# A change to a kernel

A Trainium2 kernel in Tile for eight cores. Each change is traced through the code before it is run; then its result is given, and at the end why.

## The inputs

From the reference program:

~~~python
D_MODEL = 1024
BATCH = 1
SEQ = 512
DEPTH = 1
CHUNK = 64
N_META = 16
D_CONV = D_MODEL // 4
CONV_WIDTH = 31
N_Q_HEADS = 8
N_KV_HEADS = 2
HEAD_DIM = 64
D_ATTN = N_Q_HEADS * HEAD_DIM
D_KV = N_KV_HEADS * HEAD_DIM
WINDOW = 128
N_PREV_CHUNKS = WINDOW // CHUNK - 1
N_HGRN_HEADS = 4
HGRN_DIM = 64
D_HGRN = N_HGRN_HEADS * HGRN_DIM
D_MIX = D_CONV + D_ATTN + D_HGRN
IN_SPLITS = (2 * D_CONV, D_ATTN, D_KV, D_KV, D_HGRN, D_HGRN, D_HGRN, D_HGRN)
D_IN_PROJ = 2 * D_CONV + D_ATTN + 2 * D_KV + 4 * D_HGRN
N_GROUPS = 4
EXPERTS_PER_GROUP = 8
N_EXPERTS = N_GROUPS * EXPERTS_PER_GROUP
TOP_K = 2
D_EXPERT = D_MODEL // 4
EPS = 1e-6
kernel_name = "hymba_chunked_conv_swa_hgrn2_hmoe"
_drawn_inputs = setup_float32
def setup_float32(seed: int = 0) -> dict:
    key = jax.random.key(0)
    ks = jax.random.split(key, 24)
    def n(k, shape, scale):
        return scale * jax.random.normal(k, shape, jnp.float32)
    return {
        "x": n(ks[0], (BATCH, SEQ, D_MODEL), 1.0),
        "meta_tokens": n(ks[1], (N_META, D_MODEL), 1.0),
        "mix_norm": 1.0 + n(ks[2], (DEPTH, D_MODEL), 0.02),
        "w_in": n(ks[3], (DEPTH, D_MODEL, D_IN_PROJ), D_MODEL ** -0.5),
        "conv_dw_w": n(ks[4], (DEPTH, CONV_WIDTH, D_CONV), CONV_WIDTH ** -0.5),
        "conv_dw_b": n(ks[5], (DEPTH, D_CONV), 0.02),
        "conv_ln_g": 1.0 + n(ks[6], (DEPTH, D_CONV), 0.02),
        "conv_ln_b": n(ks[7], (DEPTH, D_CONV), 0.02),
        "attn_sinks": n(ks[8], (DEPTH, N_Q_HEADS), 0.5),
        "hgrn_lb_logits": n(ks[9], (DEPTH, D_HGRN), 0.5),
        "hgrn_norm_g": 1.0 + n(ks[10], (DEPTH, D_HGRN), 0.02),
        "w_out": n(ks[11], (DEPTH, D_MIX, D_MODEL), D_MIX ** -0.5),
        "ffn_norm": 1.0 + n(ks[12], (DEPTH, D_MODEL), 0.02),
        "w_router_group": n(ks[13], (DEPTH, D_MODEL, N_GROUPS), D_MODEL ** -0.5),
        "b_router_group": n(ks[14], (DEPTH, N_GROUPS), 0.01),
        "w_router_expert": n(ks[15], (DEPTH, D_MODEL, N_EXPERTS), D_MODEL ** -0.5),
        "b_router_expert": n(ks[16], (DEPTH, N_EXPERTS), 0.01),
        "w_exp_gate": n(ks[17], (DEPTH, N_EXPERTS, D_MODEL, D_EXPERT), D_MODEL ** -0.5),
        "w_exp_up": n(ks[18], (DEPTH, N_EXPERTS, D_MODEL, D_EXPERT), D_MODEL ** -0.5),
        "w_exp_down": n(ks[19], (DEPTH, N_EXPERTS, D_EXPERT, D_MODEL), D_EXPERT ** -0.5),
        "final_norm": 1.0 + n(ks[20], (D_MODEL,), 0.02),
    }
def setup_float32(seed=0):
    import zlib
    import numpy as np
    out = dict(_drawn_inputs(seed))
    spreads = {}
    factors = {'conv_ln_g': 9.369,
     'conv_ln_b': 3.949,
     'attn_sinks': 15.319,
     'hgrn_norm_g': 11.845,
     'b_router_group': 11.442,
     'b_router_expert': 12.745,
     'final_norm': 8.67,
     'ffn_norm': 2.673}
    for name, (base, spread) in spreads.items():
        noise = np.random.default_rng([zlib.crc32(name.encode()), seed]).standard_normal(out[name].shape)
        drawn = base * np.exp(spread * noise) if base else spread * noise
        out[name] = __import__('jax').numpy.asarray(drawn.astype(out[name].dtype))
    for name, factor in factors.items():
        out[name] = (out[name] * factor).astype(out[name].dtype)
    return out
def setup_inputs():
    return {k: jnp.asarray(v).astype(jnp.bfloat16) for k, v in setup_float32(0).items()}
~~~

## The kernel

This version passes the check below. Parts that the changes do not touch are left out, as marked.

~~~python
import numpy as np
import ml_dtypes
import concourse.tile as tile
import concourse.bass as bass
from concourse import mybir
BF = mybir.dt.bfloat16
F32 = mybir.dt.float32
F16 = mybir.dt.float16
I32 = mybir.dt.int32
U8 = mybir.dt.uint8
ALU = mybir.AluOpType
AF = mybir.ActivationFunctionType
AX = mybir.AxisListType
ET = mybir.EngineType
COMPUTE = {ET.PE, ET.DVE, ET.Activation, ET.Pool}
G8 = [list(range(8))]
EPS = 1e-6
C = 96
DBG = None
def input_shard_spec():
    return {}
def _consts():
    bf = ml_dtypes.bfloat16
    r = np.arange(128)
    ident = np.eye(128)
    iota1 = np.tile(np.arange(1, C + 1)[None], (128, 1))
    lt = (r[:, None] < r[None, :])
    i4 = np.tile(np.eye(32), (4, 1))
# ... lines 29 to 56 left out
def kernel(tc, ins, outs):
# ... lines 58 to 63 left out
    V, S, P, T = nc.vector, nc.scalar, nc.gpsimd, nc.tensor
    def dbg(name, ap):
        if DBG is not None:
            DBG(nc, name, ap)
    with tc.sbuf_pool(name="sb", bufs=1) as sb, tc.psum_pool(name="ps", bufs=1) as pp:
        shared = {"X": "s1", "fin0": "s1", "fin1": "s3", "xTb": "s1", "part": "s2", "whi": "s2", "XgT": "s3", "xt": "s3", "Yg": "s4", "wt": "s4", "Z0": "s5", "wlo": "s5",
                  "tg": "s6", "dist": "s6", "sgl": "s7", "sm": "s7", "jk": "s9", "sqj": "s9", "ovf": "wo", "wo": "wo"}
        def st(shape, dt, name):
            return sb.tile(shape, dt, name=name, tag=shared.get(name, name))
        def pb(name, n=512, dt=F32):
            return pp.tile([128, n], dt, name=name, tag="b", bufs=4)
        def ph(name):
            return pp.tile([128, 2, 512], F32, name=name, tag="h", bufs=2)
# ... lines 77 to 81 left out
        D_ = nc.sync.dma_start
# ... lines 83 to 86 left out
        S.dma_start(out=xt[0:16, 4, :], in_=ins["meta_tokens"][:, :])
        NCB = 128 * 3 + 32 + C + 64
        cb = st([128, NCB], BF, "cb")
        D_(out=cb[:], in_=cb_d[:, :])
        ident, lt, pqb, i4 = cb[:, 0:128], cb[:, 128:256], cb[:, 256:384], cb[:, 384:416]
        iota1 = cb[:, 416:416 + C]
# ... lines 93 to 99 left out
        def ldw(col0, n, start):
            D_(out=wt[:, :, col0:col0 + n], in_=w_in[0, :, bass.ds(start, n)].rearrange("(k p) c -> p k c", p=128))
# ... lines 102 to 126 left out
        cvb = st([64, 3, 256], BF, "cvb")
# ... lines 128 to 137 left out
        wgu = st([128, 4, 8, 512], BF, "wgu")
        wdn = st([128, 4, 2, 1024], BF, "wdn")
        def load_expert(g, after=None):
            if after is not None:
                P.tensor_copy(wgu[0:1, g, 0, 0:1], after)
                P.tensor_copy(wgu[0:1, g, 0, 256:257], after)
                P.tensor_copy(wdn[0:1, g, 0, 0:1], after)
            D_(out=wgu[:, g, :, 0:256], in_=ins["w_exp_gate"][0, bass.ds(pid + 8 * g, 1), :, :].rearrange("e (k p) f -> p (e k) f", p=128))
            D_(out=wgu[:, g, :, 256:512], in_=ins["w_exp_up"][0, bass.ds(pid + 8 * g, 1), :, :].rearrange("e (k p) f -> p (e k) f", p=128))
            D_(out=wdn[:, g], in_=ins["w_exp_down"][0, bass.ds(pid + 8 * g, 1), :, :].rearrange("e (k p) f -> p (e k) f", p=128))
# ... lines 148 to 166 left out
        negh = st([128, 5], F32, "negh")
# ... lines 168 to 179 left out
        D = st([128, 4, 32], F32, "D")
# ... lines 181 to 209 left out
        for a in (0, 1, 2, 3, 4):
            M = 128 if a < 4 else 16
# ... lines 212 to 219 left out
        def scale_w(c0, c1, l1, eng):
            for k in range(8):
                if eng is V:
                    V.tensor_scalar(whi[:, k, c0:c1], wt[:, k, c0:c1], gmix[:, k:k + 1], None, ALU.mult)
                else:
                    S.activation(whi[:, k, c0:c1], wt[:, k, c0:c1], AF.Copy, scale=gmix[:, k:k + 1])
            for k in range(8):
                V.scalar_tensor_tensor(wlo[:, k, c0:l1], wt[:, k, c0:l1], gmix[:, k:k + 1], whi[:, k, c0:l1], ALU.mult, ALU.subtract)
# ... lines 228 to 296 left out
        def small_level(li, kt, qt):
            pl = ph("pl")
            for H in range(2):
                hs = slice(64 * H, 64 * H + 64)
                for b2 in range(2):
                    for i in range(4):
                        c = b2 * 128 + i * 32
                        T.matmul(pl[32 * i:32 * i + 32, H, b2 * 32:b2 * 32 + 32], kt[hs, c:c + 32], qt[hs, c:c + 32], start=True, stop=True, tile_position=(64 * H, 32 * i))
            return lambda: V.copy_predicated(D[:].rearrange("p (h b) t -> p h (b t)", h=2), masks[:, li, :].rearrange("p (h t) -> p h t", h=2), pl[:, :, 0:64])
        def split(hi_, lo_, src):
            S.copy(hi_, src)
            V.tensor_sub(lo_, src, hi_)
# ... lines 309 to 315 left out
        Q, K = Qs[0][:], kk[:, 16:272]
        m, li = 1, 0
        while m <= 128:
# ... lines 319 to 322 left out
                    def diag():
                        for i in range(4):
                            bl = slice(32 * i, 32 * i + 32)
                            S.copy(ATh[bl, :, bl], D[bl, :, :])
                            P.tensor_sub(ATl[bl, :, bl], D[bl, :, :], ATh[bl, :, bl])
# ... lines 328 to 342 left out
                def store(m=m, pl=pl):
                    if m == 32:
                        for i in (0, 2):
                            r_, c_ = slice(32 * i, 32 * i + 32), slice(32 * i + 32, 32 * i + 64)
                            split(ATh[r_, :, c_].rearrange("p (h b) t -> p h b t", h=2), ATl[r_, :, c_].rearrange("p (h b) t -> p h b t", h=2),
                                  pl[r_, :, 0:64].rearrange("p h (b t) -> p h b t", b=2))
                    elif m == 64:
                        split(ATh[0:64, :, 64:128].rearrange("p (h b) t -> p h b t", h=2), ATl[0:64, :, 64:128].rearrange("p (h b) t -> p h b t", h=2),
                              pl[0:64, :, 0:128].rearrange("p h (b t) -> p h b t", b=2))
                    else:
                        split(E128[0][:], E128[1][:], pl[:, :, 0:128])
# ... lines 354 to 356 left out
            def vw(ap):
                return ap.rearrange("p (n h m) -> p n h m", h=2, m=m)
# ... lines 359 to 363 left out
            Q, K = Qn, Kn
# ... lines 365 to 405 left out
        V.tensor_sub(wrl[:], wrf[:], wrh[:])
        crecv = st([64, 8, 32], F32, "crecv")
        Ya = st([128, 4, 64], F16, "Ya")
        Yh = st([128, 4, 64], BF, "Yh")
        mixers = tc.collective(replica_groups=G8, shared_outs=[crecv[:], Ya[:], Yh[:]], sems=3)
        cc = mixers.__enter__()
        hC = st([128, 272], F32, "hC")
        chl = st([128, 2, 272], BF, "chl")
        for H in range(2):
            c0 = 0 if H == 0 else 16
            rows = slice(64 * H + 32, 64 * H + 64)
            S.activation(tC[rows, c0:], uC[64 * H:64 * H + 32, c0:], AF.Tanh)
            V.scalar_tensor_tensor(hC[rows, c0:], tC[rows, c0:], 1.0, uC[rows, c0:], ALU.add, ALU.mult)
            S.copy(chl[rows, 0, c0:], hC[rows, c0:])
            V.tensor_sub(chl[rows, 1, c0:], hC[rows, c0:], chl[rows, 0, c0:])
            for j in range(4):
                cp = (V.tensor_copy, V.tensor_copy, P.tensor_copy, S.copy)[j]
                d0 = (14 if H == 0 else 286) - j
                cp(Hs[32 * j:32 * j + 32, :, d0:d0 + 272 - c0], chl[rows, :, c0:])
        sk = st([128, 1], F32, "sk")
        V.tensor_copy(sk[:], sink_b[:])
        sink8 = st([128, 1], F32, "sink8")
        V.tensor_scalar(sink8[:], sk[:], 8.0, None, ALU.mult)
        S.activation(dist[:], dist[:], AF.Copy, scale=slope[:])
        pA = pb("pA")
        pAm = pb("pAm", 64)
        for k in range(8):
            T.matmul(pA[:], whi[:, k, 352:480], xTb[:, k, 16:528], start=(k == 0), stop=(k == 7))
        for k in range(8):
            T.matmul(pAm[:, 0:16], whi[:, k, 352:480], xTb[:, k, 0:16], start=(k == 0), stop=(k == 7))
        qa = st([64, 512], F16, "qa")
        ka = st([64, 528], F16, "ka")
        S.copy(qa[:], pA[0:64, :])
        V.tensor_mul(ka[:, 0:512], pA[64:128, :], rsF[64:128, 16:528])
        V.tensor_mul(ka[:, 512:528], pAm[64:128, 0:16], rsF[64:128, 0:16])
        cvf = st([64, 3, 256], F32, "cvf")
        P.tensor_copy(cvf[:, 0, :], cvb[:, 0, :])
        P.tensor_scalar(cvf[:, 1:3, :], cvb[:, 1:3, :], 0.5, None, ALU.mult)
        gg = st([128, 4, 32], F32, "gg")
        ug = st([128, 4, 32], F32, "ug")
        for a in (4, 0, 1, 2, 3):
            pv = pb("pv")
            M = 128 if a < 4 else 16
            c0 = 16 + a * 128 if a < 4 else 0
            for k in range(8):
                lv = xTb[:, k, c0:c0 + M]
                T.matmul(pv[0:M, 0:160], lv, whi[:, k, 192:352], start=(k == 0), stop=(k == 7), skip_group_check=True)
                if k < 7:
                    T.matmul(pv[0:M, 0:96], lv, wlo[:, k, 192:288], start=False, stop=False, skip_group_check=True)
                if k == 6:
                    T.matmul(pv[0:M, 0:96], xTb[:, 7, c0:c0 + M], wlo[:, 7, 192:288], start=False, stop=False, skip_group_check=True)
            S.activation(ivh[0:M, a, :], pv[0:M, 0:64], AF.Copy, scale=rst[0:M, a:a + 1])
            V.scalar_tensor_tensor(ivl[0:M, a, :], pv[0:M, 0:64], rst[0:M, a:a + 1], ivh[0:M, a, :], ALU.mult, ALU.subtract)
            S.activation(vb[0:M, a, :], pv[0:M, 96:160], AF.Copy, scale=rst[0:M, a:a + 1])
            if a < 4:
                S.activation(ug[:, a, :], pv[:, 64:96], AF.Copy, scale=rsth[:, a:a + 1])
        S.activation(gg[:], ug[:], AF.Tanh)
        V.scalar_tensor_tensor(gg[:], gg[:], 1.0, ug[:], ALU.add, ALU.mult)
        V.tensor_tensor(gg[:], gg[:], ngb[:].unsqueeze(1).to_broadcast([128, 4, 32]), ALU.mult)
        mx = st([128, 4], F32, "mx")
        sm = st([128, 4, 208], F32, "sm")
        for j in range(4):
            sp = pb("sp", 208)
# ... lines 469 to 472 left out
            T.matmul(sp[:, c0:192], qa[:, j * 128:(j + 1) * 128], ka[:, lo_k:128 * j + 128], start=True, stop=True)
            T.matmul(sp[:, 192:208], qa[:, j * 128:(j + 1) * 128], ka[:, 512:528], start=True, stop=True)
            V.scalar_tensor_tensor(sm[:, j, :], sp[:, 0:208], rst[:, j:j + 1], dist[:, j, :], ALU.mult, ALU.add)
            V.tensor_reduce(mx[:, j:j + 1], sm[:, j, :], AX.X, ALU.max)
            V.tensor_scalar(mx[:, j:j + 1], mx[:, j:j + 1], sink8[:], -0.125, ALU.max, ALU.mult)
        pr = st([128, 4, 208], F16, "pr")
        den = st([128, 4], F32, "den")
        esk = st([128, 4], F32, "esk")
        rden = st([128, 4], F32, "rden")
        pcv = pb("pcv")
        csend = st([128, 4, 32], F32, "csend")
        z = st([64, 256], F32, "z")
        bst = st([64, 6], F32, "bst")
        mv = st([64, 2], F32, "mv")
        rv = st([64, 1], F32, "rv")
        ez = st([64, 256], F32, "ez")
        zb = st([64, 2, 256], BF, "zb")
        Yc = st([128, 4, 64], BF, "Yc")
        osq = st([128, 256], F32, "osq")
# ... lines 492 to 496 left out
        asend = st([64, 512], F16, "asend")
        with tc.manual_schedule(engines=COMPUTE):
            for b in range(4):
                i = 0
                for h in range(2):
                    for m in range(8):
                        lv = Hs[:, h, 4 * m + 128 * b:4 * m + 128 * b + 128]
                        T.matmul(pcv[:, b * 32:b * 32 + 32], lv, cwd[:, m, :], start=(i == 0), stop=(i == 15))
                        i += 1
            for j in range(4):
                S.activation(pr[:, j, :], sm[:, j, :], AF.Exp, bias=mx[:, j:j + 1], scale=0.125, accum_out=den[:, j:j + 1])
            S.copy(csend[:].rearrange("p b c -> p (b c)"), pcv[:, 0:128])
            inc_c = cc.remote_dma_broadcast_einops(crecv[:], csend[:], remote_sem=cc.sems[0], rearrange="R (S p) b c -> S (b p) R c", sizes=dict(b=4))
            oh = pb("oh")
            for tb in range(4):
                sl = slice(tb * 64, tb * 64 + 64)
                ops = []
                def three(h_, l_, c_):
                    ops.extend([(h_, ivh[:, c_, :]), (h_, ivl[:, c_, :]), (l_, ivh[:, c_, :])])
                three(ATh[:, tb, :], ATl[:, tb, :], tb)
                three(EMh[:, tb * 128:(tb + 1) * 128], EMl[:, tb * 128:(tb + 1) * 128], 4)
                if tb % 2 == 1:
                    three(E128[0][:, tb // 2, :], E128[1][:, tb // 2, :], tb - 1)
                if tb >= 2:
                    for s in range(2):
                        three(E256[0][:, s, (tb - 2) * 128:(tb - 1) * 128], E256[1][:, s, (tb - 2) * 128:(tb - 1) * 128], s)
                for i, (l_, r_) in enumerate(ops):
                    T.matmul(oh[:, sl], l_, r_, start=(i == 0), stop=(i == len(ops) - 1))
            S.activation(osq[:], oh[:, 0:256], AF.Square)
            S.activation(esk[:], mx[:], AF.Exp, bias=sk[:])
            cc.wait_inc(cc.sems[0], inc_c, acquire=[crecv[:]])
            V.tensor_add(z[:], crecv[:].rearrange("p r c -> p (r c)"), cvf[:, 0, :])
            V.bn_stats(bst[:], z[:])
            V.bn_aggr(mv[:], bst[:])
            V.tensor_scalar(rv[:], mv[:, 1:2], EPS, None, ALU.add)
            P.tensor_tensor(rv[:], rv[:], negh[0:64, 0:1], ALU.pow)
            V.tensor_add(den[:], den[:], esk[:])
            V.reciprocal(rden[:], den[:])
            for j in range(4):
                if j < 2:
                    V.tensor_scalar(pr[:, j, :], pr[:, j, :], rden[:, j:j + 1], None, ALU.mult)
                else:
                    S.activation(pr[:, j, :], pr[:, j, :], AF.Copy, scale=rden[:, j:j + 1])
            V.tensor_reduce(hr[:], osq[:].rearrange("p (b e) -> p b e", b=4), AX.X, ALU.add)
            V.tensor_scalar(hr[:], hr[:], 1.0 / 64, EPS, ALU.mult, ALU.add)
            P.tensor_tensor(hr[:], hr[:], negh[:, 0:4], ALU.pow)
            pT = pb("pT", 512, F16)
            pT2 = pb("pT2", 512, F16)
            for j in range(4):
                T.transpose(pT[:, j * 128:(j + 1) * 128], pr[:, j, 64:192], identh)
            for j in range(1, 4):
                T.transpose(pT2[64:128, j * 128:(j + 1) * 128], pr[:, j, 0:64], identh, tile_position=(0, 64))
            for j in range(4):
                T.transpose(pT2[0:16, j * 128:(j + 1) * 128], pr[:, j, 192:208], identh, tile_position=(0, 0))
            S.copy(pTs[:], pT[:])
            V.tensor_scalar(z[:], z[:], mv[:, 0:1], rv[:], ALU.subtract, ALU.mult)
            V.tensor_mul(z[:], z[:], cvf[:, 1, :])
            V.tensor_add(z[:], z[:], cvf[:, 2, :])
            S.activation(ez[:], z[:], AF.Tanh)
            V.tensor_copy(pTp[64:128, 128:512], pT2[64:128, 128:512])
            V.tensor_copy(pTm[0:16, :], pT2[0:16, :])
# ... lines 558 to 565 left out
            V.tensor_tensor(yh[:], gg[:], oh[:, 0:256].rearrange("p (b e) -> p b e", b=4)[:, :, 0:32], ALU.mult)
            S.copy(yb[:, :, 0, :], yh[:])
            V.tensor_sub(yb[:, :, 1, :], yh[:], yb[:, :, 0, :])
            pyt = pb("pyt", 512, BF)
            for tb in range(4):
                T.transpose(pyt[0:64, tb * 128:(tb + 1) * 128], yb[:, tb].rearrange("p h e -> p (h e)"), ident)
            S.copy(asend[:].rearrange("c (s b p) -> c b s p", s=8, b=4), po[0:64, :].rearrange("c (b s p) -> c b s p", b=4, s=8))
            inc_a = cc.remote_dma_broadcast_einops(Ya[:], asend[:], remote_sem=cc.sems[1], rearrange="R (c p) (S t) -> S (R p) c t", sizes=dict(c=4, t=64))
            V.scalar_tensor_tensor(z[:], ez[:], 1.0, z[:], ALU.add, ALU.mult)
            V.tensor_copy(hsend[:].rearrange("c (s b p) -> c b s p", s=8, b=4), pyt[0:64, :].rearrange("c (b s p) -> c b s p", b=4, s=8))
            inc_h = cc.remote_dma_broadcast_einops(Yh[:], hsend[:], remote_sem=cc.sems[2], rearrange="R (c p) (S t) -> S (R p) c t", sizes=dict(c=4, t=64))
            S.copy(zb[:, 0, :], z[:])
            V.tensor_sub(zb[:, 1, :], z[:], zb[:, 0, :])
            pct = pb("pct", 256, BF)
            for h_ in range(2):
                for k in range(2):
                    T.transpose(pct[:, (h_ * 2 + k) * 64:(h_ * 2 + k + 1) * 64], zb[:, h_, k * 128:(k + 1) * 128], ident[0:64, 0:64])
            V.tensor_copy(Yc[:].rearrange("p c t -> p (c t)"), pct[:])
        dbg("asend", asend[:])
        dbg("yh", yh[:].rearrange("p b e -> p (b e)"))
        dbg("Yc", Yc[:].rearrange("p c t -> p (c t)"))
        cc.wait_inc(cc.sems[1], inc_a, acquire=[Ya[:]])
        cc.wait_inc(cc.sems[2], inc_h, acquire=[Yh[:]])
        mixers.__exit__(None, None, None)
        dbg("Yh", Yh[:].rearrange("p c t -> p (c t)"))
        dbg("Ya", Ya[:].rearrange("p c t -> p (c t)"))
        part = st([128, 4, 1024], BF, "part")
        P.memset(part[:], 0.0)
        thr = st([1, 5], F32, "thr")
        for i in range(5):
            P.memset(thr[:, i:i + 1], float(C * (i + 1)))
        load_expert(2, Yh[0:1, 0, 0:1])
        pw = pb("pw")
        kts = [(Yc[:, 0], 0), (Yc[:, 1], 1), (Yc[:, 2], 0), (Yc[:, 3], 1)] + [(Ya[:, c], 2 + c) for c in range(4)] + \
              [(Yh[:, 0], 6), (Yh[:, 1], 7), (Yh[:, 2], 6), (Yh[:, 3], 7)]
        for i, (yt, kr) in enumerate(kts):
            for j in range(2):
                for q_ in range(4):
                    T.matmul(pw[32 * q_:32 * q_ + 32, j * 256:(j + 1) * 256], yt[:, 32 * j:32 * j + 32], wo[:, kr, q_ * 256:(q_ + 1) * 256],
                             start=(i == 0 and j == 0), stop=(i == 11), tile_position=(0, 32 * q_), skip_group_check=True)
        h = st([128, 2, 256], F32, "h")
        jk = st([128, 256], F32, "jk")
        hh = st([128, 2, 256], BF, "hh")
        hl_ = st([128, 2, 256], BF, "hl_")
        sqs = st([128, 2], F32, "sqs")
        r2 = st([128, 3], F32, "r2")
        V.memset(r2[:], 1.0)
        hg = st([128, 2, 256], F32, "hg")
        xs = st([128, 2, 256], BF, "xs")
        X = st([128, 8, 512], BF, "X")
# ... lines 616 to 618 left out
        def rowscale(hp, name):
            s_ = st([128, 1], F32, "s_" + name)
            S.activation(jk[:], hp, AF.Square, accum_out=s_[:])
            pS = pb("ps_" + name, 64)
            T.matmul(pS[:, 0:1], pqf[:], s_[:], start=True, stop=True)
            r_ = st([128, 1], F32, "r_" + name)
            V.tensor_scalar(r_[:], pS[:, 0:1], 1.0 / 1024, EPS, ALU.mult, ALU.add)
            P.tensor_tensor(r_[:], r_[:], negh[:, 0:1], ALU.pow)
            return r_
        dispatch = tc.collective(replica_groups=G8, shared_outs=[X[:], cw8[:]], sems=2)
        cc = dispatch.__enter__()
        with tc.manual_schedule(engines=COMPUTE):
            for j in range(2):
                V.tensor_add(h[:, j, :], pw[:, j * 256:(j + 1) * 256], x_own[:, j, :])
                S.activation(jk[:], h[:, j, :], AF.Square, accum_out=sqs[:, j:j + 1])
            V.tensor_copy(hh[:], h[:])
            P.tensor_sub(hl_[:], h[:], hh[:])
            xtp = pb("xtp", 512, BF)
            for fb in range(2):
                for j in range(2):
                    T.transpose(xtp[:, (fb * 2 + j) * 128:(fb * 2 + j + 1) * 128], hh[:, j, fb * 128:(fb + 1) * 128], ident)
            pS = pb("pS", 64)
            T.matmul(pS[:, 0:2], pqf[:], sqs[:], start=True, stop=True)
            for j in range(2):
                T.matmul(pS[32 * j:32 * j + 32, 2:3], pqf[:, 0:32], sqs[:, j:j + 1], start=True, stop=True, tile_position=(0, 32 * j), skip_group_check=True)
            V.tensor_scalar(r2[:, 0:2], pS[:, 0:2], 1.0 / 1024, EPS, ALU.mult, ALU.add)
            V.tensor_scalar(r2[0:64, 2:3], pS[0:64, 2:3], 1.0 / 1024, EPS, ALU.mult, ALU.add)
            P.tensor_tensor(r2[:], r2[:], negh[:, 0:3], ALU.pow)
            for j in range(2):
                V.tensor_tensor(hg[:, j, :], h[:, j, :], gffn[:], ALU.mult)
            for fb in range(2):
                S.copy(xT[:, fb].rearrange("p q j t -> p j q t"), xtp[:, fb * 256:(fb + 1) * 256].rearrange("p (j q t) -> p j q t", j=2, q=4))
            xtl = pb("xtl", 512, BF)
            for fb in range(2):
                for j in range(2):
                    T.transpose(xtl[:, (fb * 2 + j) * 128:(fb * 2 + j + 1) * 128], hl_[:, j, fb * 128:(fb + 1) * 128], ident)
            for fb in range(2):
                S.copy(xT[:, 2 + fb].rearrange("p q j t -> p j q t"), xtl[:, fb * 256:(fb + 1) * 256].rearrange("p (j q t) -> p j q t", j=2, q=4))
            V.tensor_scalar(xs[:, 0, :], hg[:, 0, :], r2[:, 0:1], None, ALU.mult)
            S.activation(xs[:, 1, :], hg[:, 1, :], AF.Copy, scale=r2[:, 1:2])
            inc_x = cc.remote_dma_broadcast_einops(X[:], xs[:].rearrange("p j f -> p (j f)"), remote_sem=cc.sems[0], repeat="R (x p) f -> S (R p) x f", sizes=dict(x=8))
            prt = pb("prt", 64)
            i = 0
            for hl, wr_ in ((0, wrh), (0, wrl), (1, wrh)):
                for fb in range(2):
                    for q_ in range(4):
                        T.matmul(prt[0:64, 0:36], xT[:, 2 * hl + fb, q_].rearrange("p j t -> p (j t)"), wr_[:, q_ * 2 + fb, :], start=(i == 0), stop=(i == 23))
                        i += 1
            V.scalar_tensor_tensor(lg[:], prt[0:64, 0:36], r2[0:64, 2:3], rb_b[:], ALU.mult, ALU.add)
            wps2 = ph("wps2")
            for i in range(12):
                T.matmul(wps2[:, 0, :], ones_b[:], xs[:].rearrange("p j f -> p (j f)"), start=True, stop=True)
        dbg("h", h[:].rearrange("p j f -> p (j f)"))
        dbg("lg", lg[:])
        gmx = st([64, 1], F32, "gmx")
        V.tensor_reduce(gmx[:], lg[:, 0:4], AX.X, ALU.max)
        pen = st([64, 4], F32, "pen")
        V.tensor_scalar(pen[:], lg[:, 0:4], gmx[:], -1.0e30, ALU.is_lt, ALU.mult)
        ngm = st([64, 1], F32, "ngm")
        V.tensor_scalar(ngm[:], gmx[:], -1.0, None, ALU.mult)
        eg = st([64, 4], F32, "eg")
        gs = st([64, 1], F32, "gs")
        S.activation(eg[:], lg[:, 0:4], AF.Exp, bias=ngm[:], accum_out=gs[:])
        le = st([64, 32], F32, "le")
        V.tensor_tensor(le[:].rearrange("p (g e) -> p g e", g=4), lg[:, 4:36].rearrange("p (g e) -> p g e", g=4),
                        pen[:].unsqueeze(2).to_broadcast([64, 4, 8]), ALU.add)
        top = st([64, 8], F32, "top")
        V.max(top[:], le[:])
        nm1 = st([64, 1], F32, "nm1")
        V.tensor_scalar(nm1[:], top[:, 0:1], -1.0, None, ALU.mult)
        ee = st([64, 32], F32, "ee")
        S.activation(ee[:], le[:], AF.Exp, bias=nm1[:])
        e2 = st([64, 1], F32, "e2")
        S.activation(e2[:], top[:, 1:2], AF.Exp, bias=nm1[:])
        dn = st([64, 1], F32, "dn")
        V.scalar_tensor_tensor(dn[:], e2[:], 1.0, gs[:], ALU.add, ALU.mult)
        V.reciprocal(dn[:], dn[:])
        ms2 = st([64, 32], F32, "ms2")
# ... lines 697 to 702 left out
        cc.wait_inc(cc.sems[1], inc_w, acquire=[cw8[:]])
        dispatch.__exit__(None, None, None)
        load_expert(3, cw8[0:1, 0, 0:1])
        w = cw8[:].rearrange("p a (g c) -> p (a g) c", g=4)[:, :, bass.ds(vid, 1)].rearrange("p s o -> p (s o)")
        mk = st([128, 16], BF, "mk")
        V.tensor_scalar(mk[:], w, 0.0, None, ALU.is_gt)
        pc = pb("pc", 64)
        T.matmul(pc[:, 0:16], lt, mk[:], start=True, stop=False, skip_group_check=True)
# ... lines 711 to 716 left out
        pos = st([128, 16], F32, "pos")
        V.scalar_tensor_tensor(pos[:], pc[:, 0:16], 1.0, mk[:], ALU.add, ALU.mult)
        wtb = st([128, 4], BF, "wtb")
        with nc.allow_low_precision("one nonzero bf16 term"):
            V.tensor_reduce(wtb[:], w.rearrange("p (a g) -> p a g", g=4), AX.X, ALU.add)
        NS = 4 * C
# ... lines 723 to 728 left out
        tg = st([128, 4, 2 * C], F32, "tg")
        sgl = st([128, 4, 2 * C], F32, "sgl")
        flip = [0]
        pys = {}
        def evac(out, in_):
            flip[0] ^= 1
            (V.tensor_copy if flip[0] else S.copy)(out, in_)
        def gather(gp):
            for k in range(8):
                pg = pb("pg")
                for a in range(4):
                    lv = X[:, (k // 2) * 2 + a % 2, (a // 2) * 256 + (k % 2) * 128:(a // 2) * 256 + (k % 2) * 128 + 128]
                    T.matmul(pg[:, 0:2 * C], lv, sel[:, a, gp * 2 * C:(gp + 1) * 2 * C], start=(a == 0), stop=(a == 3))
                (S.copy if gp == 0 else evac)(XgT[:, k, gp * 2 * C:(gp + 1) * 2 * C], pg[:, 0:2 * C])
        def gate_up(g):
            pgu = pb("pgu")
            for ft in range(4):
                for k in range(8):
                    T.matmul(pgu[:, ft * C:(ft + 1) * C], wgu[:, g, k, ft * 128:(ft + 1) * 128], XgT[:, k, g * C:(g + 1) * C], start=(k == 0), stop=(k == 7))
            S.activation(tg[:, g], pgu[:, 0:2 * C], AF.Tanh, scale=0.5)
            V.scalar_tensor_tensor(sgl[:, g], tg[:, g], 1.0, pgu[:, 0:2 * C], ALU.add, ALU.mult)
            V.scalar_tensor_tensor(act[:, g].rearrange("p h s -> p (h s)"), sgl[:, g], 0.5, pgu[:, 2 * C:4 * C], ALU.mult, ALU.mult)
        def down(g):
            for n in range(2):
                for h2 in range(2):
                    for i in range(3):
                        u = 3 * g + i
                        if u % 4 == 0 and n == 0 and h2 == 0:
                            pys[u // 4] = ph("py")
                        c_ = 32 * (u % 4)
                        T.matmul(pys[u // 4][c_:c_ + 32, n, :], act[:, g, h2, 32 * i:32 * i + 32], wdn[:, g, h2, n * 512:(n + 1) * 512],
                                 start=(h2 == 0), stop=(h2 == 1), tile_position=(0, c_), skip_group_check=True)
        def down_out(g):
            (V.tensor_copy if g == 3 else S.copy)(Yg[:, g - 1, :].rearrange("p (n f) -> p n f", n=2), pys[g - 1][:])
        def combine():
            pws = pb("pws", 64)
            for i in range(3):
                for a in range(4):
                    T.matmul(pws[:, i:i + 1], sel[:, a, i * 128:(i + 1) * 128], wtb[:, a:a + 1], start=(a == 0), stop=(a == 3))
            V.tensor_copy(wsl[:], pws[:, 0:3])
            for i in range(3):
                pt = pb("pct2", 512, BF)
                for a in range(4):
                    T.transpose(pt[:, a * 128:(a + 1) * 128], sel[:, a, i * 128:(i + 1) * 128], ident)
                S.activation(cT[:, i].rearrange("p a t -> p (a t)"), pt[:], AF.Copy, scale=wsl[:, i:i + 1])
        for gp in range(2):
            for a in range(4):
                for g in (2 * gp, 2 * gp + 1):
                    V.tensor_scalar(sel[:, a, g * C:(g + 1) * C], iota1, pos[:, a * 4 + g:a * 4 + g + 1], None, ALU.is_equal)
        nx = st([1, 5], F32, "nx")
        nxc = st([1, 4, 5], F32, "nxc")
        V.tensor_tensor(nxc[:], pc[0:1, 16:20].unsqueeze(2).to_broadcast([1, 4, 5]), thr[:].unsqueeze(1).to_broadcast([1, 4, 5]), ALU.is_gt)
        V.tensor_reduce(nx[:, 0:4], nxc[:], AX.X, ALU.add)
        V.tensor_reduce(nx[:, 4:5], nx[:, 0:4], AX.X, ALU.add)
        nxi = st([1, 5], I32, "nxi")
        V.tensor_copy(nxi[:], nx[:])
        with tc.manual_schedule(engines={ET.PE}):
            gather(0)
            gate_up(0)
            gate_up(1)
            down(0)
            gather(1)
            n_all = nc.values_load(nxi[0:1, 4:5], min_val=0, max_val=5)
            down(1)
            down_out(1)
            combine()
            gate_up(2)
            gate_up(3)
            down(2)
        Z = [st([128, 2, 1024], BF, "Z%d" % j) for j in range(2)]
        with tc.If(n_all > 0):
            ovf = st([128, 8192], BF, "ovf")
            XgX = ovf[:, 0:8 * C].rearrange("p (k s) -> p k s", k=8)
            selX = ovf[:, 1024:1024 + 4 * C].rearrange("p (a s) -> p a s", a=4)
            YgX = ovf[0:C, 2048:3072]
            cTX = ovf[0:C, 3072:3584]
            actX = ovf[:, 4096:4096 + 2 * C]
            posx = st([128, 4, 1], F32, "posx")
            with tc.For_i(0, 4, 1) as g:
                n_g = nc.values_load(nxi[0:1, bass.ds(g, 1)], min_val=0, max_val=5)
                V.tensor_copy(posx[:], pos[:].rearrange("p (a g) -> p a g", g=4)[:, :, bass.ds(g, 1)])
                with tc.For_i(0, n_g, 1):
                    V.tensor_scalar(posx[:], posx[:], -float(C), None, ALU.add)
                    for a in range(4):
                        V.tensor_scalar(selX[:, a, :], iota1, posx[:, a, :], None, ALU.is_equal)
                    for k in range(8):
                        pg = pb("pgx")
                        for a in range(4):
                            lv = X[:, (k // 2) * 2 + a % 2, (a // 2) * 256 + (k % 2) * 128:(a // 2) * 256 + (k % 2) * 128 + 128]
                            T.matmul(pg[:, 0:C], lv, selX[:, a, :], start=(a == 0), stop=(a == 3))
                        evac(XgX[:, k, :], pg[:, 0:C])
                    pgu = pb("pgux")
                    for ft in range(4):
                        for k in range(8):
                            T.matmul(pgu[:, ft * C:(ft + 1) * C], wgu[:, bass.ds(g, 1), k, ft * 128:(ft + 1) * 128], XgX[:, k, :], start=(k == 0), stop=(k == 7))
                    S.activation(tg[:, 0], pgu[:, 0:2 * C], AF.Tanh, scale=0.5)
                    V.scalar_tensor_tensor(sgl[:, 0], tg[:, 0], 1.0, pgu[:, 0:2 * C], ALU.add, ALU.mult)
                    V.scalar_tensor_tensor(actX, sgl[:, 0], 0.5, pgu[:, 2 * C:4 * C], ALU.mult, ALU.mult)
                    pyx = ph("pyx")
                    for n in range(2):
                        for h2 in range(2):
                            T.matmul(pyx[0:C, n, :], actX[:, h2 * C:(h2 + 1) * C], wdn[:, bass.ds(g, 1), h2, n * 512:(n + 1) * 512], start=(h2 == 0), stop=(h2 == 1))
                    V.tensor_copy(YgX[:, 0:512], pyx[0:C, 0, :])
                    S.copy(YgX[:, 512:1024], pyx[0:C, 1, :])
                    pwx = pb("pwx", 64)
                    for a in range(4):
                        T.matmul(pwx[0:C, 0:1], selX[:, a, :], wtb[:, a:a + 1], start=(a == 0), stop=(a == 3))
                    wsx = st([128, 1], F32, "wsx")
                    V.tensor_copy(wsx[0:C], pwx[0:C, 0:1])
                    pt = pb("pctx", 512, BF)
                    for a in range(4):
                        T.transpose(pt[0:C, a * 128:(a + 1) * 128], selX[:, a, :], ident)
                    S.activation(cTX, pt[0:C, :], AF.Copy, scale=wsx[0:C])
                    for a in range(4):
                        for n in range(2):
                            px = pb("px")
                            T.matmul(px[:], cTX[:, a * 128:(a + 1) * 128], YgX[:, n * 512:(n + 1) * 512], start=True, stop=True)
                            pv_ = part[:, a, n * 512:(n + 1) * 512]
                            V.tensor_add(pv_, px[:], pv_)
        down_out(2)
        down(3)
        down_out(3)
        fin_ = [st([128, 8, 256], BF, "fin%d" % j) for j in range(2)]
        fin = [t_[:] for t_ in fin_]
        fo = [st([128, 256], BF, "fo%d" % j) for j in range(2)]
        h2_ = [st([128, 256], F32, "h2_%d" % j) for j in range(2)]
        def store(j):
            for a2 in range(2):
                (nc.sync if a2 == 0 else nc.scalar).dma_start(
                    out=outs[0][0].rearrange("(j a r) (q f) -> j a r q f", j=2, a=2, q=4)[j, a2],
                    in_=fin[j].rearrange("r (q a) f -> a r q f", a=2)[a2])
        with tc.collective(replica_groups=G8, shared_outs=[Z[0][:], Z[1][:], fin[0], fin[1]], sems=4) as cc:
            incs = []
            for j in range(2):
                quads = [(a, n, pb("pq2")) for a in (2 * j, 2 * j + 1) for n in range(2)]
                for a, n, pq2 in quads:
                    for i in range(3 if j else 2):
                        T.matmul(pq2[:], cT[:, i, a, :], Yg[:, i, n * 512:(n + 1) * 512], start=(i == 0), stop=(i == 2 and n == 0))
                    if n == 1:
                        T.matmul(pq2[:], ident, part[:, a, 512:1024], start=False, stop=(j == 1))
                for a, n, pq2 in quads:
                    if j == 0:
                        T.matmul(pq2[:], cT[:, 2, a, :], Yg[:, 2, n * 512:(n + 1) * 512], start=False, stop=True)
                    if n == 0:
                        V.tensor_add(part[:, a, 0:512], pq2[:], part[:, a, 0:512])
                    else:
                        S.copy(part[:, a, 512:1024], pq2[:])
                incs.append(cc.remote_dma_broadcast_einops(Z[j][:].rearrange("p a f -> p (a f)"), part[:, 2 * j:2 * j + 2, :].rearrange("p a f -> p (a f)"),
                                                           remote_sem=cc.sems[j], rearrange="R (S p) f -> S (R p) f"))
            incs2 = []
# ... lines 879 to 894 left out
~~~

## The check

Each version is built for the chip and then run in the instruction-level simulator with its race detector on. The run must end, and the outputs must be finite and agree with the reference within bounds. A version can fail by a data race, a semaphore race, a deadlock, NaN or inf, wrong values, a read of memory that it has not written, or a refusal by the build. The simulator fills memory that was never written with NaN and refuses most reads of bytes that still belong to an earlier tile. Tile gives a tile its slot at its first write; tiles of one tag take their slots in the order in which the code first writes them, while other ready work may be reordered; a deadlock over slots is found when the kernel is built. The race detector takes semaphore waits and drains, with what follows from them, as order. Queue order serves between TensorE's matmuls and transposes, except in the row-tile case below; on another engine it does not order a compute instruction's write after an earlier compute instruction's read, whatever the distance. It also counts as data races, when nothing orders them, two engines on one PSUM bank and 32-partition quadrant, reads included; two matmuls from different row tiles of one tiling mode into one bank and quadrant; and two Pool instructions in which different Q7 cores both read or both write the same 16 partitions, the cores being counted from each operand's start partition. A wait on an engine's compute instruction covers its earlier compute instructions. Most reads of SBUF or PSUM bytes last written under another tensor's name are refused, padding included.

## Change 1, to the kernel above

~~~diff
--- before.py
+++ after.py
@@ -439,8 +439,6 @@
         V.tensor_mul(ka[:, 0:512], pA[64:128, :], rsF[64:128, 16:528])
         V.tensor_mul(ka[:, 512:528], pAm[64:128, 0:16], rsF[64:128, 0:16])
         cvf = st([64, 3, 256], F32, "cvf")
-        P.tensor_copy(cvf[:, 0, :], cvb[:, 0, :])
-        P.tensor_scalar(cvf[:, 1:3, :], cvb[:, 1:3, :], 0.5, None, ALU.mult)
         gg = st([128, 4, 32], F32, "gg")
         ug = st([128, 4, 32], F32, "ug")
         for a in (4, 0, 1, 2, 3):
@@ -479,6 +477,8 @@
         den = st([128, 4], F32, "den")
         esk = st([128, 4], F32, "esk")
         rden = st([128, 4], F32, "rden")
+        P.tensor_copy(cvf[:, 0, :], cvb[:, 0, :])
+        P.tensor_scalar(cvf[:, 1:3, :], cvb[:, 1:3, :], 0.5, None, ALU.mult)
         pcv = pb("pcv")
         csend = st([128, 4, 32], F32, "csend")
         z = st([64, 256], F32, "z")
@@ -503,10 +503,12 @@
                         lv = Hs[:, h, 4 * m + 128 * b:4 * m + 128 * b + 128]
                         T.matmul(pcv[:, b * 32:b * 32 + 32], lv, cwd[:, m, :], start=(i == 0), stop=(i == 15))
                         i += 1
-            for j in range(4):
+            for j in range(2):
                 S.activation(pr[:, j, :], sm[:, j, :], AF.Exp, bias=mx[:, j:j + 1], scale=0.125, accum_out=den[:, j:j + 1])
             S.copy(csend[:].rearrange("p b c -> p (b c)"), pcv[:, 0:128])
             inc_c = cc.remote_dma_broadcast_einops(crecv[:], csend[:], remote_sem=cc.sems[0], rearrange="R (S p) b c -> S (b p) R c", sizes=dict(b=4))
+            for j in range(2, 4):
+                S.activation(pr[:, j, :], sm[:, j, :], AF.Exp, bias=mx[:, j:j + 1], scale=0.125, accum_out=den[:, j:j + 1])
             oh = pb("oh")
             for tb in range(4):
                 sl = slice(tb * 64, tb * 64 + 64)
@@ -525,11 +527,6 @@
             S.activation(osq[:], oh[:, 0:256], AF.Square)
             S.activation(esk[:], mx[:], AF.Exp, bias=sk[:])
             cc.wait_inc(cc.sems[0], inc_c, acquire=[crecv[:]])
-            V.tensor_add(z[:], crecv[:].rearrange("p r c -> p (r c)"), cvf[:, 0, :])
-            V.bn_stats(bst[:], z[:])
-            V.bn_aggr(mv[:], bst[:])
-            V.tensor_scalar(rv[:], mv[:, 1:2], EPS, None, ALU.add)
-            P.tensor_tensor(rv[:], rv[:], negh[0:64, 0:1], ALU.pow)
             V.tensor_add(den[:], den[:], esk[:])
             V.reciprocal(rden[:], den[:])
             for j in range(4):
@@ -537,6 +534,11 @@
                     V.tensor_scalar(pr[:, j, :], pr[:, j, :], rden[:, j:j + 1], None, ALU.mult)
                 else:
                     S.activation(pr[:, j, :], pr[:, j, :], AF.Copy, scale=rden[:, j:j + 1])
+            V.tensor_add(z[:], crecv[:].rearrange("p r c -> p (r c)"), cvf[:, 0, :])
+            V.bn_stats(bst[:], z[:])
+            V.bn_aggr(mv[:], bst[:])
+            V.tensor_scalar(rv[:], mv[:, 1:2], EPS, None, ALU.add)
+            P.tensor_tensor(rv[:], rv[:], negh[0:64, 0:1], ALU.pow)
             V.tensor_reduce(hr[:], osq[:].rearrange("p (b e) -> p b e", b=4), AX.X, ALU.add)
             V.tensor_scalar(hr[:], hr[:], 1.0 / 64, EPS, ALU.mult, ALU.add)
             P.tensor_tensor(hr[:], hr[:], negh[:, 0:4], ALU.pow)
@@ -589,8 +591,6 @@
         mixers.__exit__(None, None, None)
         dbg("Yh", Yh[:].rearrange("p c t -> p (c t)"))
         dbg("Ya", Ya[:].rearrange("p c t -> p (c t)"))
-        part = st([128, 4, 1024], BF, "part")
-        P.memset(part[:], 0.0)
         thr = st([1, 5], F32, "thr")
         for i in range(5):
             P.memset(thr[:, i:i + 1], float(C * (i + 1)))
@@ -603,6 +603,8 @@
                 for q_ in range(4):
                     T.matmul(pw[32 * q_:32 * q_ + 32, j * 256:(j + 1) * 256], yt[:, 32 * j:32 * j + 32], wo[:, kr, q_ * 256:(q_ + 1) * 256],
                              start=(i == 0 and j == 0), stop=(i == 11), tile_position=(0, 32 * q_), skip_group_check=True)
+        part = st([128, 4, 1024], BF, "part")
+        P.memset(part[:], 0.0)
         h = st([128, 2, 256], F32, "h")
         jk = st([128, 256], F32, "jk")
         hh = st([128, 2, 256], BF, "hh")
@@ -632,7 +634,7 @@
                 V.tensor_add(h[:, j, :], pw[:, j * 256:(j + 1) * 256], x_own[:, j, :])
                 S.activation(jk[:], h[:, j, :], AF.Square, accum_out=sqs[:, j:j + 1])
             V.tensor_copy(hh[:], h[:])
-            P.tensor_sub(hl_[:], h[:], hh[:])
+            V.tensor_sub(hl_[:], h[:], hh[:])
             xtp = pb("xtp", 512, BF)
             for fb in range(2):
                 for j in range(2):
@@ -666,7 +668,7 @@
                         i += 1
             V.scalar_tensor_tensor(lg[:], prt[0:64, 0:36], r2[0:64, 2:3], rb_b[:], ALU.mult, ALU.add)
             wps2 = ph("wps2")
-            for i in range(12):
+            for i in range(9):
                 T.matmul(wps2[:, 0, :], ones_b[:], xs[:].rearrange("p j f -> p (j f)"), start=True, stop=True)
         dbg("h", h[:].rearrange("p j f -> p (j f)"))
         dbg("lg", lg[:])
@@ -782,7 +784,8 @@
         V.tensor_reduce(nx[:, 4:5], nx[:, 0:4], AX.X, ALU.add)
         nxi = st([1, 5], I32, "nxi")
         V.tensor_copy(nxi[:], nx[:])
-        with tc.manual_schedule(engines={ET.PE}):
+        Z = [st([128, 2, 1024], BF, "Z%d" % j) for j in range(2)]
+        with tc.manual_schedule(engines={ET.PE, ET.DVE, ET.Activation}):
             gather(0)
             gate_up(0)
             gate_up(1)
@@ -795,59 +798,58 @@
             gate_up(2)
             gate_up(3)
             down(2)
-        Z = [st([128, 2, 1024], BF, "Z%d" % j) for j in range(2)]
-        with tc.If(n_all > 0):
-            ovf = st([128, 8192], BF, "ovf")
-            XgX = ovf[:, 0:8 * C].rearrange("p (k s) -> p k s", k=8)
-            selX = ovf[:, 1024:1024 + 4 * C].rearrange("p (a s) -> p a s", a=4)
-            YgX = ovf[0:C, 2048:3072]
-            cTX = ovf[0:C, 3072:3584]
-            actX = ovf[:, 4096:4096 + 2 * C]
-            posx = st([128, 4, 1], F32, "posx")
-            with tc.For_i(0, 4, 1) as g:
-                n_g = nc.values_load(nxi[0:1, bass.ds(g, 1)], min_val=0, max_val=5)
-                V.tensor_copy(posx[:], pos[:].rearrange("p (a g) -> p a g", g=4)[:, :, bass.ds(g, 1)])
-                with tc.For_i(0, n_g, 1):
-                    V.tensor_scalar(posx[:], posx[:], -float(C), None, ALU.add)
-                    for a in range(4):
-                        V.tensor_scalar(selX[:, a, :], iota1, posx[:, a, :], None, ALU.is_equal)
-                    for k in range(8):
-                        pg = pb("pgx")
+            with tc.If(n_all > 0):
+                ovf = st([128, 8192], BF, "ovf")
+                XgX = ovf[:, 0:8 * C].rearrange("p (k s) -> p k s", k=8)
+                selX = ovf[:, 1024:1024 + 4 * C].rearrange("p (a s) -> p a s", a=4)
+                YgX = ovf[0:C, 2048:3072]
+                cTX = ovf[0:C, 3072:3584]
+                actX = ovf[:, 4096:4096 + 2 * C]
+                posx = st([128, 4, 1], F32, "posx")
+                with tc.For_i(0, 4, 1) as g:
+                    n_g = nc.values_load(nxi[0:1, bass.ds(g, 1)], min_val=0, max_val=5)
+                    V.tensor_copy(posx[:], pos[:].rearrange("p (a g) -> p a g", g=4)[:, :, bass.ds(g, 1)])
+                    with tc.For_i(0, n_g, 1):
+                        V.tensor_scalar(posx[:], posx[:], -float(C), None, ALU.add)
                         for a in range(4):
-                            lv = X[:, (k // 2) * 2 + a % 2, (a // 2) * 256 + (k % 2) * 128:(a // 2) * 256 + (k % 2) * 128 + 128]
-                            T.matmul(pg[:, 0:C], lv, selX[:, a, :], start=(a == 0), stop=(a == 3))
-                        evac(XgX[:, k, :], pg[:, 0:C])
-                    pgu = pb("pgux")
-                    for ft in range(4):
+                            V.tensor_scalar(selX[:, a, :], iota1, posx[:, a, :], None, ALU.is_equal)
                         for k in range(8):
-                            T.matmul(pgu[:, ft * C:(ft + 1) * C], wgu[:, bass.ds(g, 1), k, ft * 128:(ft + 1) * 128], XgX[:, k, :], start=(k == 0), stop=(k == 7))
-                    S.activation(tg[:, 0], pgu[:, 0:2 * C], AF.Tanh, scale=0.5)
-                    V.scalar_tensor_tensor(sgl[:, 0], tg[:, 0], 1.0, pgu[:, 0:2 * C], ALU.add, ALU.mult)
-                    V.scalar_tensor_tensor(actX, sgl[:, 0], 0.5, pgu[:, 2 * C:4 * C], ALU.mult, ALU.mult)
-                    pyx = ph("pyx")
-                    for n in range(2):
-                        for h2 in range(2):
-                            T.matmul(pyx[0:C, n, :], actX[:, h2 * C:(h2 + 1) * C], wdn[:, bass.ds(g, 1), h2, n * 512:(n + 1) * 512], start=(h2 == 0), stop=(h2 == 1))
-                    V.tensor_copy(YgX[:, 0:512], pyx[0:C, 0, :])
-                    S.copy(YgX[:, 512:1024], pyx[0:C, 1, :])
-                    pwx = pb("pwx", 64)
-                    for a in range(4):
-                        T.matmul(pwx[0:C, 0:1], selX[:, a, :], wtb[:, a:a + 1], start=(a == 0), stop=(a == 3))
-                    wsx = st([128, 1], F32, "wsx")
-                    V.tensor_copy(wsx[0:C], pwx[0:C, 0:1])
-                    pt = pb("pctx", 512, BF)
-                    for a in range(4):
-                        T.transpose(pt[0:C, a * 128:(a + 1) * 128], selX[:, a, :], ident)
-                    S.activation(cTX, pt[0:C, :], AF.Copy, scale=wsx[0:C])
-                    for a in range(4):
+                            pg = pb("pgx")
+                            for a in range(4):
+                                lv = X[:, (k // 2) * 2 + a % 2, (a // 2) * 256 + (k % 2) * 128:(a // 2) * 256 + (k % 2) * 128 + 128]
+                                T.matmul(pg[:, 0:C], lv, selX[:, a, :], start=(a == 0), stop=(a == 3))
+                            evac(XgX[:, k, :], pg[:, 0:C])
+                        pgu = pb("pgux")
+                        for ft in range(4):
+                            for k in range(8):
+                                T.matmul(pgu[:, ft * C:(ft + 1) * C], wgu[:, bass.ds(g, 1), k, ft * 128:(ft + 1) * 128], XgX[:, k, :], start=(k == 0), stop=(k == 7))
+                        S.activation(tg[:, 0], pgu[:, 0:2 * C], AF.Tanh, scale=0.5)
+                        V.scalar_tensor_tensor(sgl[:, 0], tg[:, 0], 1.0, pgu[:, 0:2 * C], ALU.add, ALU.mult)
+                        V.scalar_tensor_tensor(actX, sgl[:, 0], 0.5, pgu[:, 2 * C:4 * C], ALU.mult, ALU.mult)
+                        pyx = ph("pyx")
                         for n in range(2):
-                            px = pb("px")
-                            T.matmul(px[:], cTX[:, a * 128:(a + 1) * 128], YgX[:, n * 512:(n + 1) * 512], start=True, stop=True)
-                            pv_ = part[:, a, n * 512:(n + 1) * 512]
-                            V.tensor_add(pv_, px[:], pv_)
-        down_out(2)
-        down(3)
-        down_out(3)
+                            for h2 in range(2):
+                                T.matmul(pyx[0:C, n, :], actX[:, h2 * C:(h2 + 1) * C], wdn[:, bass.ds(g, 1), h2, n * 512:(n + 1) * 512], start=(h2 == 0), stop=(h2 == 1))
+                        V.tensor_copy(YgX[:, 0:512], pyx[0:C, 0, :])
+                        S.copy(YgX[:, 512:1024], pyx[0:C, 1, :])
+                        pwx = pb("pwx", 64)
+                        for a in range(4):
+                            T.matmul(pwx[0:C, 0:1], selX[:, a, :], wtb[:, a:a + 1], start=(a == 0), stop=(a == 3))
+                        wsx = st([128, 1], F32, "wsx")
+                        V.tensor_copy(wsx[0:C], pwx[0:C, 0:1])
+                        pt = pb("pctx", 512, BF)
+                        for a in range(4):
+                            T.transpose(pt[0:C, a * 128:(a + 1) * 128], selX[:, a, :], ident)
+                        S.activation(cTX, pt[0:C, :], AF.Copy, scale=wsx[0:C])
+                        for a in range(4):
+                            for n in range(2):
+                                px = pb("px")
+                                T.matmul(px[:], cTX[:, a * 128:(a + 1) * 128], YgX[:, n * 512:(n + 1) * 512], start=True, stop=True)
+                                pv_ = part[:, a, n * 512:(n + 1) * 512]
+                                V.tensor_add(pv_, px[:], pv_)
+            down_out(2)
+            down(3)
+            down_out(3)
         fin_ = [st([128, 8, 256], BF, "fin%d" % j) for j in range(2)]
         fin = [t_[:] for t_ in fin_]
         fo = [st([128, 256], BF, "fo%d" % j) for j in range(2)]
~~~

### Trace

1. Hunks in order.
 - (a) The two Pool writes of `cvf` move below the `sm` loop.
 - (b) In the mixer block `csend`, and the broadcast that follows it, now come after two of the four Exps. The other two Exps follow the broadcast.
 - (c) The `z`/`bst`/`mv`/`rv` chain moves below the `pr` scaling.
 - (d) `part` and its Pool memset (tag `s2`) move below the `pw` matmuls.
 - (e) `hl_` goes from Pool to VectorE.
 - (f) The idle `wps2` matmuls go from 12 to 9.
 - (g) The `Z` tile() calls move up.
 - (h) The expert block's schedule fixes PE, DVE and Activation, where before it fixed PE only. The `If` and `down_out(2)`, `down(3)`, `down_out(3)` move inside that block, in the same code order.

2. (a) Who writes `cvf` before it is read? `P.tensor_copy(cvf[:, 0, :], ...)` and `P.tensor_scalar(cvf[:, 1:3, :], ...)` still precede the manual block. The first read is `V.tensor_add(z[:], ..., cvf[:, 0, :])`. `cvb` is the same source. Both Pool operands start at partition 0 with 64 partitions, so each core keeps its own 16 partitions. The two outputs are disjoint planes. This closes.

3. (b) Do all four columns of `den` exist before use? `range(2)` writes columns 0 and 1, and `range(2, 4)` writes 2 and 3. The reader `V.tensor_add(den[:], den[:], esk[:])` comes later in code, and `esk` is made after the Exps on the same engine. `S.copy(csend...)` reads `pcv`, whose 64 matmuls precede it. The increment `inc_c` on `cc.sems[0]` is issued once and waited for once, with `acquire=[crecv[:]]`, as before. No semaphore changes its count.

4. (c) Does the moved chain still follow the wait and precede its readers? `cc.wait_inc(cc.sems[0], inc_c, ...)` stays above `V.tensor_add(z[:], crecv...)`. The first user of `mv` and `rv` is `V.tensor_scalar(z[:], z[:], mv[:, 0:1], rv[:], ...)`, which follows `S.copy(pTs[:], pT[:])`, below the new place. `P.tensor_tensor(rv...)` now stands before `P.tensor_tensor(hr...)`, as it did. The orders on PE, DVE, ACT and Pool in this block remain projections of one code order, so no cycle arises among them.

5. (d) `part` has tag `s2`, shared with `whi`. The last printed reads of `whi` are in the `pA`, `pAm` and `pv` matmuls, all earlier in code. The memset is still the first write of `part`, and its first reader is the `If` body or the final stage. The `pw` matmuls between the two places touch `Yc`, `Ya`, `Yh`, `wo` and PSUM. The slot request moves later only. This closes.

6. (e) `V.tensor_sub(hl_[:], h[:], hh[:])` reads two SBUF tensors, both starting at partition 0, and writes bf16 to SBUF. That is legal for VectorE. It follows `V.tensor_copy(hh[:], h[:])` on the same engine, and Tile supplies the semaphore for the read after write. The `xtl` transposes read it later. (f) `wps2` has no reader, and every one of its matmuls has `start=True, stop=True`. Nine trips change no value.

7. (g) `Z` gets its slot at its first write, in the last collective, so moving the tile() call does not change the order of tag `s5`.

8. (h) Question: can every slot request inside the block be met if ACT and DVE must keep code order? The tag in doubt is `h`: `ph` gives `bufs=2`. The users are `pys` and, in the `If`, `pyx`.
 - `down(0)`: u = 0, 1, 2. At u = 0, `pys[0] = ph("py")`.
 - `down(1)`: u = 3 completes `pys[0]`. At u = 4, `pys[1]` takes the second slot; u = 5 also writes it.
 - `down_out(1)` is `S.copy(Yg[:, 0, :]..., pys[0][:])`, and this is the last access of `pys[0]`. One slot is free.
 - `down(2)`: u = 6, 7 complete `pys[1]`. At u = 8, `pys[2]` takes the freed slot.
 After `down(2)` both slots are held: `pys[1]` is still to be read by `down_out(2)`, while `pys[2]` is still to be written at u = 9, 10, 11 by `down(3)` and read by `down_out(3)`. Did `wps2` hold a slot as well? It has no later access, so it is released long before.

9. What does the `If` need? In its body `pyx = ph("pyx")` is first written by `T.matmul(pyx[0:C, n, :], ...)`. The branch is decided at run time, but the slot is assigned when the kernel is built, whatever `n_all` will be. So a third `h` tile must be given a slot before `down_out(2)` in code order. It can come only from `pys[1]`, whose release depends on `S.copy(Yg[:, 1, :]..., pys[1][:])`, or from `pys[2]`, whose release needs still more.

10. How did the earlier code get past this? There `down_out(2)` also stood below the `If`, but ACT was not in the fixed set, and it stood outside the block. Its inputs are complete after `down(2)`, and nothing in the `If` writes `pys[1]` or `Yg`. It was ready work, and the scheduler could put it ahead of the `If`, freeing the slot that `pyx` needs.

11. Is that freedom left after the change? `with tc.manual_schedule(engines={ET.PE, ET.DVE, ET.Activation})` now encloses the `If` and `down_out(2)`. For g = 2, `(V.tensor_copy if g == 3 else S.copy)` selects ScalarE. The `If` body holds ScalarE work (`S.activation(tg[:, 0], ...)`, `S.copy(YgX[:, 512:1024], ...)`), and an `If` is scheduled as one discrete unit. So on ACT `down_out(2)` must follow the whole `If`. The `If` waits for `pyx`, `pyx` waits for the release of `pys[1]`, that release waits for `down_out(2)`, and `down_out(2)` waits for the `If`. The cycle is closed.

12. Could `pys[2]` break it? Its release needs `down(3)` on PE, now also fixed behind the `If`, and then `V.tensor_copy` for g = 3, on DVE, also fixed behind it. No third buffer exists.

13. Remaining places: tag `b` with 4 slots. `gather`, `gate_up` and `combine` each read their tile before the next few are needed, in one code order, so four slots serve. `pgx`, `pgux`, `pwx`, `pctx` and `px` are likewise consumed inside the loop body. `ovf` shares tag `wo` with a tile last read by the `pw` matmuls; this closes. Left-out lines do not bear on tag `h` between `down(0)` and the `If`.

14. Weighing: hunks (a) to (g) keep values and order. Hunk (h) makes a slot cycle on tag `h` that does not depend on timing or on data, and slot deadlocks are found during the build. The forecast is a deadlock reported before any simulation starts.

Verdict before the run: it deadlocks (chance of passing: 4 in 100).

### Result

The version deadlocked.

~~~text
concourse.bass_interp.DeadlockException: Deadlock detected!
Tile fin0_1934 (needed by I-1940, InstRemoteDMABroadcastHostgenTriggerAnt from kernel.py::862) is waiting for a slot of tag 's1' of pool 'sb' (bufs=1); all of that tag's slots are held by X_1251.
Tile pyx_1875 (needed by I-1744, BassTileConditionalBlock from kernel.py::801) is waiting for a slot of tag 'h' of pool 'ps' (bufs=2); all of that tag's slots are held by py_1614, py_1733.
If the tiles on a line above must be live at the same time, raise bufs= for their tag or give some of them another tag.
Core 0, ins I-1919, InstTensorCopy from kernel.py::764 deadlocked waiting for instruction I-1744, BassTileConditionalBlock from kernel.py::801 to start in instruction I-1919
Core 0, ins I-1920, InstMatmult from kernel.py::761 deadlocked waiting for instruction I-1744, BassTileConditionalBlock from kernel.py::801 to start in instruction I-1920
Core 0, ins I-1921, InstMatmult from kernel.py::761 deadlocked waiting for instruction I-1920, InstMatmult from kernel.py::761 to start in instruction I-1921
Core 0, ins I-1922, InstMatmult from kernel.py::761 deadlocked waiting for instruction I-1920, InstMatmult from kernel.py::761 to start in instruction I-1922
Core 0, ins I-1924, InstMatmult from kernel.py::761 deadlocked waiting for instruction I-1922, Inst
~~~

## Trying a fix

Steps 9 to 11 of the trace found it: `pyx_1875` of I-1744 lacks one of two `h` slots, held by `py_1614` and `py_1733`, while the `down_out` copy I-1919 waits for I-1744. A repair is to put `down_out(2)`, which frees `pys[1]`, above the `If`.

~~~diff
--- before.py
+++ after.py
@@ -799,4 +799,5 @@
             gate_up(3)
             down(2)
+            down_out(2)
             with tc.If(n_all > 0):
                 ovf = st([128, 8192], BF, "ovf")
@@ -848,5 +849,4 @@
                                 pv_ = part[:, a, n * 512:(n + 1) * 512]
                                 V.tensor_add(pv_, px[:], pv_)
-            down_out(2)
             down(3)
             down_out(3)
~~~

`down(2)` finishes units 6 and 7, so `pys[1]` is complete and its copy can run before the `If`. `pyx` then takes that slot while `pys[2]` keeps the other until `down_out(3)`, so two slots suffice. `X` is released after the `If`, which frees `s1` for `fin0`. `Yg[:, 1, :]` is not touched in the `If`. The remaining risk is a fault that the deadlock hid, such as a race from the other hunks. Chance of passing: 88 in 100.

The patched version passed the check.

The run confirms that with `down_out(2)` above the `If` two `h` slots suffice and that the deadlock hid no second fault that this check finds, though it was not run on a chip. It tests the hunks together, so none is proven alone. The patch cures the fault. It gives up only the change's place for one ScalarE copy, now fixed ahead of the `If`. Moving the copy was not the only possible repair: leaving Activation out of the fixed engines could also let it run before the `If`, but that was not run and drops part of the change.

## Why change 1 failed

The rule is that, once all slots of its tag are held, a tile gets one only when an earlier holder is released, and that a fixed engine order can put that release behind the request. The check's text says that slot deadlocks are found when the kernel is built. The rest is in the code's order.

In the kernel before the change `down_out(2)` stood outside a block that fixed PE only, so it could likely be ordered before the `If`.

On a chip. The build stops while the instructions are being ordered, so no program exists and nothing reaches a chip.

The trace in hindsight. The forecast of a deadlock was right, by the right cause. Steps 8, 9 and 11 decided it. The passing run of the patched version bears them out: moving that one copy removed the deadlock.

Step 10's account of the earlier ordering is inferred; no run shows that order. Step 13 did not list the wait of `fin0` on tag `s1`. It was a consequence and not a second cause, for it went away with no edit to that tag.

To carry over. When a conditional block is moved into a manual schedule that fixes more engines, count for each tag it uses the tiles still live at that point, and check that none of the last reads whose slots it needs is now ordered behind the block.
